# A change to a kernel

A Trainium2 kernel in Tile. Each change is traced through the code before it is run; then its result is given, and at the end why.

## The inputs

From the reference program:

~~~python
D_MODEL = 1024
BATCH = 1
SEQ = 256
DEPTH = 2
BRANCH_W = 512
N_BRANCH = 3
D_FF = 2816
MACARON_W = 0.5
EPS = 1e-6
NEG_INF = -1e30
GM_GROUPS = 4
GM_CH = BRANCH_W // GM_GROUPS
GM_CHUNK = 128
NSA_HEADS = 8
NSA_KV_GROUPS = 2
NSA_HPG = NSA_HEADS // NSA_KV_GROUPS
HEAD_DIM = 64
ROT_DIM = HEAD_DIM // 4
ROPE_THETA = 500000.0
CMP_BLOCK = 32
CMP_STRIDE = 16
CMP_HIDDEN = 2 * HEAD_DIM
SLC_BLOCK = 64
SLC_TOPK = 16
WINDOW = 512
NSA_QCHUNK = 64
FORCE_SCORE = 1e4
CONV_W = 3
A_COLS = 2 * BRANCH_W
Q_COLS = NSA_HEADS * HEAD_DIM
KV_COLS = 6 * NSA_KV_GROUPS * HEAD_DIM
NG_COLS = 3 * NSA_HEADS
C_COLS = 3 * BRANCH_W
IN_COLS = A_COLS + Q_COLS + KV_COLS + NG_COLS + C_COLS
IN_SPLITS = (A_COLS, A_COLS + Q_COLS, A_COLS + Q_COLS + KV_COLS,
             A_COLS + Q_COLS + KV_COLS + NG_COLS)
kernel_name = "hybrid_gmlp_nsa_shortconv_macaron"
_first_inputs = setup_inputs
_narrow_inputs = setup_inputs
~~~

The reference program's inputs, by name, type and shape:

~~~text
x: float32 [1, 256, 1024]
c: float32 [1, 1024]
mod_w: float32 [2, 1024, 9216]
mod_b: float32 [2, 9216]
norm_g: float32 [2, 6, 1024]
ffn_w13: float32 [2, 2, 1024, 5632]
ffn_w2: float32 [2, 2, 2816, 1024]
w_in: float32 [2, 1024, 3864]
gm_ln_g: float32 [2, 512]
gm_ln_b: float32 [2, 512]
gm_ws: float32 [2, 4, 128, 128]
gm_bs: float32 [2, 4, 128]
cmp_pe: float32 [2, 2, 32, 64]
cmp_w1: float32 [2, 2, 2048, 128]
cmp_w2: float32 [2, 2, 128, 64]
conv_w: float32 [2, 3, 512]
w_branch: float32 [2, 3, 512, 1024]
w_gate: float32 [2, 1024, 3072]
w_out: float32 [2, 1024, 1024]
~~~

## The kernel

This version passes the check below. Parts that the changes do not touch are left out, as marked.

~~~python
from collections import deque
from contextlib import ExitStack
import concourse.bass as bass
import concourse.tile as tile
from concourse import mybir
from concourse._compat import with_exitstack
from concourse.masks import make_identity
F32 = mybir.dt.float32
F32R = mybir.dt.float32r
BF16 = mybir.dt.bfloat16
AF = mybir.ActivationFunctionType
ALU = mybir.AluOpType
AX = mybir.AxisListType
PSUM = bass.MemoryType.PSUM
L = 2
S = 256
D = 1024
FF = 2816
P = 128
NT = 2
NCH = FF // 256
EPS = 1e-6
NEG = -1e30
GELU_C = 0.035677408136300125
GELU_K = 22.363860002236387
RAW_BUFS = 3
UNIT_BUFS = 8
HOLD_CH = 4
HOLD_END = 2
OUT_END = 4
OUT_AT = 3
S4 = 14
F1 = 3
F2 = (5, 6)
LAG = 2
PEND_AT = 4
MSTEP0 = (0, 1, 2, 4, 1, 2, 1, 2)
MSTEP = (2, 2, 1, 1, 1, 1, 1, 1, 1)
AFTER = (0, 0, 2, 3, 4, 5, 6, 6)
N0 = 4
S2 = 9
MIX_STEP = (2, 1, 1, 1, 0, 0, 0, 0, 1, 2, 2, 2)
N_PAIRS = L * (2 * 33 + 40 + 36)
def consts():
# ... lines 45 to 47 left out
    inv = (1.0 / (500000.0 ** (np.arange(0, 16, 2, dtype=np.float32) / 16.0))).astype(np.float32)
    ang = (pos[:, None] * inv[None, :]).astype(np.float32)
    cos, sin = np.cos(ang).astype(np.float32), np.sin(ang).astype(np.float32)
    cos16 = np.concatenate([cos, cos], 1).reshape(NT, P, 16).transpose(1, 0, 2)
    sin16 = np.concatenate([sin, sin], 1).reshape(NT, P, 16).transpose(1, 0, 2)
    q = np.arange(P)
    diag = np.where(q[None, :] <= q[:, None], 0.0, NEG).astype(np.float32)
    t = np.arange(S).reshape(NT, P).T
    end = np.arange(15) * 16 + 31
    ok = end[None, None, :] <= t[:, :, None]
    cbias = np.where(ok, 0.0, NEG).astype(np.float32)
    cone = ok.astype(np.float32)
    o["rope"] = np.concatenate([cos16.reshape(P, 32), sin16.reshape(P, 32)], 1)
    own = (np.arange(P)[:, None] // 15 == np.arange(8)[None, :]).astype(np.float32)
    o["mask"] = np.concatenate([diag, cbias.reshape(P, 30), cone.reshape(P, 30), own], 1)
    return o
@with_exitstack
def trunk(ctx: ExitStack, tc: tile.TileContext, order, x_in, c_in, wst, smalls, gmws, ng_rows, modb, lnrows, rope_c, mask_c, out):
    nc = tc.nc
    E = ctx.enter_context
    cp = E(tc.tile_pool(name="cp", bufs=1))
    rawp = E(tc.tile_pool(name="rawp", bufs=RAW_BUFS))
    wp = E(tc.tile_pool(name="wp", bufs=UNIT_BUFS))
    sp = E(tc.tile_pool(name="sp", bufs=1))
    ps_y = E(tc.tile_pool(name="ps_y", bufs=4, space=PSUM))
    ps_m = E(tc.tile_pool(name="ps_m", bufs=2, space=PSUM))
    ps_t = E(tc.tile_pool(name="ps_t", bufs=2, space=PSUM))
    V, A, G, T = nc.vector, nc.scalar, nc.gpsimd, nc.tensor
    def s4(name, shape=(P, NT, 512), dt=F32):
        return sp.tile(list(shape), dt, name=name, tag="s4", bufs=S4)
    def s2(name, shape=(P, NT, 256), dt=F32):
        return sp.tile(list(shape), dt, name=name, tag="s2", bufs=S2)
    def yt_tile(name, shape, dt=F32R):
        return sp.tile(list(shape), dt, name=name, tag="s4", bufs=S4)
    def sm(name, shape, bufs=4):
        return sp.tile(list(shape), F32, name=name, tag=name, bufs=bufs)
    def y_tile(name, n=2):
        return [ps_y.tile([P, 512], F32, name=name, tag="y") for _ in range(n)]
    def m_tile(name):
        return ps_m.tile([P, 512], F32, name=name, tag="m")
    def t_tile(name):
        return ps_t.tile([P, 512], F32, name=name, tag="t")
    sizes = [("cT", 8), ("ngT", L * 3 * 8), ("mbT", L * 6 * 8), ("conv", L * 12), ("pe", L * 32), ("bs", L * 4), ("cw2", L * 256)]
    tot = sum(n for _, n in sizes)
    sml = cp.tile([P, tot], F32, name="sml")
    early = 8 + L * 3 * 8 + L * 6 * 8
    crow1 = s4("crow1", (1, D))
    nc.sync.dma_start(crow1, c_in)
    nc.sync.dma_start(sml[:, :early], smalls[:, :early])
    view, at = {}, 0
    for n, w in sizes:
        view[n] = sml[:, at : at + w]
        at += w
    x_t = [cp.tile([P, D], F32, name=f"x{t}") for t in range(NT)]
    rope = cp.tile([P, 2, NT, 16], F32, name="rope")
    mask = cp.tile([P, 196], F32, name="mask")
    ident = cp.tile([P, P], F32, name="ident")
    make_identity(nc, ident)
    ones_r = cp.tile([P, P], F32R, name="ones_r")
    G.memset(ones_r.bitcast(F32), 1.0)
    mhalf = cp.tile([P, 16], F32, name="mhalf")
    G.memset(mhalf, -0.5)
    kcB = cp.tile([P, 2, 30], F32, name="kcB")
    G.memset(kcB, 0.0)
    cact = cp.tile([P, 8], F32, name="cact")
    cth = cp.tile([P, 8], F32, name="cth")
    A.activation(cth, view["cT"], AF.Tanh, scale=0.5)
    V.scalar_tensor_tensor(out=cact, in0=cth, scalar=1.0, in1=view["cT"], op0=ALU.add, op1=ALU.mult)
    V.tensor_scalar(cact, cact, 0.5, None, op0=ALU.mult)
    crow2 = s4("crow2", (1, D))
    A.activation(crow2, crow1, AF.Tanh, scale=0.5)
    V.scalar_tensor_tensor(out=crow2, in0=crow2, scalar=1.0, in1=crow1, op0=ALU.add, op1=ALU.mult)
    V.tensor_scalar(crow2, crow2, 0.5, None, op0=ALU.mult)
    crow = cp.tile([P, D], F32, name="crow")
    for h in range(2):
        pt = t_tile("crow")
        T.matmul(pt, lhsT=ones_r[0:1].bitcast(F32), rhs=crow2[:, h * 512 : (h + 1) * 512], start=True, stop=True)
        A.activation(crow[:, h * 512 : (h + 1) * 512], pt, AF.Copy)
    def load(desc, cols=2048):
        i = len(order)
        order.append(desc)
        raw = rawp.tile([P, 2048], F32, name="raw", tag="raw")
        nc.sync.dma_start(raw[:, :cols], wst[i, :, :cols])
        return raw
    def units(desc, width=1024):
        raw = load(desc, 2 * width)
        res = []
        for u in range(2):
            hi = wp.tile([P, 1024], F32R, name="hi", tag="hi")
            lo = wp.tile([P, 1024], F32R, name="lo", tag="lo")
            src = raw[:, u * width : (u + 1) * width]
            A.activation(hi[:, :width], src, AF.Copy)
            V.tensor_tensor(lo[:, :width], src, hi[:, :width].bitcast(F32), ALU.subtract)
            res.append((hi, lo))
        return res
    def mm3(o, xh, xl, wh, wl, start, stop):
        T.matmul(o, lhsT=xh, rhs=wh, start=start, stop=False)
        T.matmul(o, lhsT=xh, rhs=wl, start=False, stop=False)
        T.matmul(o, lhsT=xl, rhs=wh, start=False, stop=stop)
    def rows(ap2, n):
        return bass.AP(tensor=ap2.tensor, offset=ap2.offset, ap=[[0, P], [1, n]])
    mods = {}
    def mod_cols(l, i):
        raw_c = cp.tile([P, 8, 2], F32, name="mraw", tag="mraw", bufs=2)
        o = cp.tile([P, 8, 2], F32, name="mcol", tag="mcol", bufs=2)
        mods[(l, i)] = o
        mb = view["mbT"][:, (l * 3 + i) * 16 : (l * 3 + i + 1) * 16].rearrange("p (j k) -> p k j", j=2)
        for k in range(8):
# ... lines 156 to 161 left out
            if k < 7:
                yield
        if not (l == 0 and i == 0):
            V.tensor_tensor(o, raw_c, mb, ALU.add)
            V.scalar_tensor_tensor(out=o[:, :, 1], in0=o[:, :, 1], scalar=1.0, in1=view["ngT"][:, (l * 3 + i) * 8 : (l * 3 + i + 1) * 8], op0=ALU.add, op1=ALU.mult)
        yield
    def mod_gate(l, i):
        acc = s4("acc", (P, D))
        G.memset(acc, 0.0)
        G.dma_start(acc[0:1, :], modb[l, 3 * i + 2])
        for h in range(4):
# ... lines 173 to 176 left out
            if h < 3:
                yield
        o = cp.tile([P, D], F32, name="gate", tag="gate", bufs=1)
        nc.sync.dma_start(o, rows(ng_rows[l, i], D))
        ah, al = s4("ah", (P, D), F32R), s4("al", (P, D), F32R)
        A.activation(ah, acc, AF.Copy)
        V.tensor_tensor(al, acc, ah.bitcast(F32), ALU.subtract)
        yield
        for h in range(2):
            pt = t_tile("modg")
            hs = slice(h * 512, (h + 1) * 512)
            T.matmul(pt, lhsT=ones_r, rhs=ah[:, hs], start=True, stop=False)
            T.matmul(pt, lhsT=ones_r, rhs=al[:, hs], start=False, stop=True)
            V.scalar_tensor_tensor(out=o[:, hs], in0=pt, scalar=1.0 if i == 1 else 0.5, in1=o[:, hs], op0=ALU.mult, op1=ALU.mult)
        mods[(l, i, "g")] = o
        yield
    jobs = deque()
    def mod_step(n=1):
        for _ in range(n):
            while jobs:
                try:
                    next(jobs[0])
                    break
                except StopIteration:
                    jobs.popleft()
    def mod_all():
        while jobs:
            mod_step()
    def rstd(name, ss, n):
        v = sm(name + "v", [P, 2])
        V.tensor_scalar(v[:, 0:1], ss[:, 0:1], 1.0 / n, EPS, op0=ALU.mult, op1=ALU.add)
        V.scalar_tensor_tensor(out=v[:, 1:2], in0=ss[:, 1:2], scalar=1.0 / n, in1=v[:, 0:1], op0=ALU.mult, op1=ALU.add)
        r = sm(name + "r", [P, 1])
        G.tensor_tensor(r, v[:, 1:2], mhalf[:, 0:1], ALU.pow)
        return r
    def square(src, ss):
        j = cp.tile([P, 512], BF16, name="junk", tag="junk", bufs=2)
        A.activation(j, src, AF.Square, accum_out=ss)
    halves = [slice(0, 512), slice(512, 1024)]
    def post(t, y, g):
        ss = sm("ssy", [P, 2])
        u = s4("u", (P, D))
        for i, h in enumerate(halves):
            square(y[i], ss[:, i : i + 1])
            if i == 0:
                V.tensor_tensor(u[:, h], y[i], g[:, h], ALU.mult)
        r = rstd("ry", ss, D)
        V.tensor_tensor(u[:, h], y[i], g[:, h], ALU.mult)
        for h in halves:
            V.scalar_tensor_tensor(out=x_t[t][:, h], in0=u[:, h], scalar=r, in1=x_t[t][:, h], op0=ALU.mult, op1=ALU.add)
    def norm(t):
        ss = sm("ssx", [P, 2])
        for i, h in enumerate(halves):
            square(x_t[t][:, h], ss[:, i : i + 1])
        r = rstd("rx", ss, D)
        xn = s4("xn", (P, D))
        for h in halves:
            V.tensor_scalar(xn[:, h], x_t[t][:, h], r, None, op0=ALU.mult)
        return xn
    def modulate(t, xn, hT, mc):
        h32 = s4("h32", (P, 8, P))
        for hh in range(2):
            pt = t_tile("xT")
            for i in range(4):
                k = 4 * hh + i
                T.transpose(out=pt[:, i * P : (i + 1) * P], in_=xn[:, k * P : (k + 1) * P], identity=ident)
            for i in range(4):
                k = 4 * hh + i
# ... lines 245 to 252 left out
    def hT_tiles():
        return [cp.tile([P, 8, S], F32R, name=f"hT{i}", tag=f"hT{i}", bufs=1) for i in range(2)]
    def proj_steps(o, t, hT, us, width, kpu=2):
        n = len(us) * kpu
        for k in range(n):
            hi, lo = us[k // kpu]
            c = (k % kpu) * width
            ts = slice(t * P, (t + 1) * P)
            mm3(o, hT[0][:, k, ts], hT[1][:, k, ts], hi[:, c : c + width], lo[:, c : c + width], k == 0, k == n - 1)
            yield
    def proj(*args):
        for _ in proj_steps(*args):
            pass
# ... lines 266 to 285 left out
    def first_two(ps, us, widths, hT, pend):
        for t in range(NT):
            for i in range(2):
                for k, _ in enumerate(proj_steps(ps(i, t), t, hT, us[i], widths[i])):
                    if t == 0 and i == 1 and k == PEND_AT:
                        pend()
    def ffn(l, f, hT, pend, nxt):
        hid = {}
        def chunk_units(j):
            return units(("w13", l, f, j, 0)) + units(("w13", l, f, j, 1))
        def gate_t(t, pm, st):
            if t == 0:
                st["h"] = s2("ht")
            h = st["h"][:, t]
            A.activation(h, pm[:, :256], AF.Tanh, scale=0.5)
            V.scalar_tensor_tensor(out=h, in0=h, scalar=1.0, in1=pm[:, :256], op0=ALU.add, op1=ALU.mult)
            V.tensor_tensor(h, h, pm[:, 256:], ALU.mult)
        def chunk_end(j):
            pt = t_tile("hT")
            for t in range(NT):
                for k in range(2):
                    T.transpose(out=pt[:, k * S + t * P : k * S + (t + 1) * P], in_=st[j]["h"][:, t, k * P : (k + 1) * P], identity=ident)
            o = s4("hid", (P, 2, 512), F32R)
            A.activation(o[:, 0], pt, AF.Copy, scale=0.5)
            V.scalar_tensor_tensor(out=o[:, 1], in0=pt, scalar=0.5, in1=o[:, 0].bitcast(F32), op0=ALU.mult, op1=ALU.subtract)
            hid[j] = o
        y = [None, None]
        w2 = {}
        def down_t(js, t):
            if js[0] == 0:
                y[t] = y_tile("yf")
            for n, ns in enumerate(halves):
                for j in js:
                    for k in range(2):
                        kt = 2 * j + k
                        hi, lo = w2[j][k]
                        c = slice(k * S + t * P, k * S + (t + 1) * P)
                        mm3(y[t][n], hid[j][:, 0, c], hid[j][:, 1, c], hi[:, ns], lo[:, ns], kt == 0, kt == 2 * NCH - 1)
        def down(j):
            w2[j] = units(("w2", l, f, j))
            for t in range(NT):
                down_t([j], t)
# ... lines 328 to 365 left out
        def ps(i, t):
            if (i, t) == (0, 1):
                gate_t(0, pms[0, 0], st[0])
            if (i, t) == (1, 1):
                gate_t(0, pms[1, 0], st[1])
            pms[i, t] = m_tile("gu")
            return pms[i, t]
# ... lines 373 to 400 left out
        def held(t, part):
            if part == 0:
                down_t([first_held], t)
                if t == 0:
                    chunk_end(NCH - 1)
                for j in range(first_held + 1, NCH - HOLD_END):
                    down_t([j], t)
            else:
                down_t(range(NCH - HOLD_END, NCH), t)
        return finish(held, y, mods[(l, 2 * f, "g")], nxt)
    def transposed(src, name):
        for h in range(2):
            pt = t_tile(name)
            for i in range(2):
                for t in range(NT):
                    T.transpose(out=pt[:, i * S + t * P : i * S + (t + 1) * P], in_=src[:, t, (2 * h + i) * P : (2 * h + i + 1) * P], identity=ident)
            yield h, pt.rearrange("p (a b) -> p a b", a=2)
    def mixing(l, hT, pend, nxt):
        def in_units(lo_c, n):
            return units(("in", l, ((lo_c, n),), 0)) + units(("in", l, ((lo_c, n),), 1))
        def chunk_steps(evac, us, name, width=512, src=None, kpu=2, ts=range(NT)):
            for t, o in zip(ts, y_tile(name, len(ts))):
                yield from proj_steps(o[:, :width], t, src or hT, us, width, kpu)
                evac(t, o)
        def gelu2(o, xx, p):
            A.activation(p, xx, AF.Square)
            V.scalar_tensor_tensor(out=p, in0=p, scalar=GELU_K, in1=xx, op0=ALU.add, op1=ALU.mult)
            A.activation(p, p, AF.Tanh, scale=GELU_C)
            V.scalar_tensor_tensor(out=o, in0=p, scalar=1.0, in1=xx, op0=ALU.add, op1=ALU.mult)
        KV = 1024 + 512
# ... lines 431 to 434 left out
        cB = (kv[1], kv[3], kv[5])
        merged, rest = [None, None], []
        def bulk():
            def run(us, name, evac, hooks, **kw):
                for k, _ in enumerate(chunk_steps(evac, us, name, **kw)):
                    if k in hooks:
                        hooks[k]()
                    yield
            h2 = s4("h2")
            yield from run(in_units(C0 + 512, 512), "cg", lambda t, p: A.activation(h2[:, t], p, AF.Copy), {})
            yield from run(in_units(C0 + 1024, 512), "xt", lambda t, p: V.tensor_tensor(h2[:, t], h2[:, t], p, ALU.mult), {})
            mod_step(MIX_STEP[4])
            h2T, cv = s4("h2T", (P, 4, S)), s4("cv", (P, 4, S))
            def conv():
                for h, pt in transposed(h2, "h2t"):
                    A.activation(h2T[:, 2 * h : 2 * h + 2], pt, AF.Copy)
                for k in range(4):
                    w = [view["conv"][:, (l * 4 + k) * 3 + i : (l * 4 + k) * 3 + i + 1] for i in range(3)]
                    V.tensor_scalar(cv[:, k], h2T[:, k], w[2], None, op0=ALU.mult)
                    V.scalar_tensor_tensor(out=cv[:, k, 1:], in0=h2T[:, k, : S - 1], scalar=w[1], in1=cv[:, k, 1:], op0=ALU.mult, op1=ALU.add)
                    V.scalar_tensor_tensor(out=cv[:, k, 2:], in0=h2T[:, k, : S - 2], scalar=w[0], in1=cv[:, k, 2:], op0=ALU.mult, op1=ALU.add)
            bg = s4("bg")
            yield from run(in_units(C0, 512), "bg", lambda t, p: A.activation(bg[:, t], p, AF.Copy), {6: conv})
            yT[2] = [s4("yTc", (P, 4, S), F32R) for _ in range(2)]
            def gated():
                for h, pt in transposed(bg, "bgt"):
                    hs = slice(2 * h, 2 * h + 2)
                    V.tensor_tensor(cv[:, hs], cv[:, hs], pt, ALU.mult)
                    A.activation(yT[2][0][:, hs], cv[:, hs], AF.Copy)
                    V.tensor_tensor(yT[2][1][:, hs], cv[:, hs], yT[2][0][:, hs].bitcast(F32), ALU.subtract)
            mod_step(MIX_STEP[5])
            ws = s2("ws", (P, 4, P))
            nc.sync.dma_start(ws, gmws[l])
            G.affine_select(out=ws, in_=ws, pattern=[[0, 4], [1, P]], compare_op=ALU.is_ge, fill=0.0, base=0, channel_multiplier=-1)
            wsh, wsl = s2("wsh", (P, 4, P), F32R), s2("wsl", (P, 4, P), F32R)
            A.activation(wsh, ws, AF.Copy)
            V.tensor_tensor(wsl, ws, wsh.bitcast(F32), ALU.subtract)
            ln = s4("ln", (P, 2, 512))
            nc.sync.dma_start(ln.rearrange("p a b -> p (a b)"), rows(lnrows[l], 1024))
            v2, vh, vl = s4("v2"), s4("vh", dt=F32R), s4("vl", dt=F32R)
            def normed(t, p):
                o = v2[:, t]
                gelu2(o, p, o)
                st, mv = sm("bst", [P, 6], bufs=2), sm("mv", [P, 2], bufs=2)
                V.bn_stats(out=st, in_=o)
                V.bn_aggr(out=mv, in_=st)
                vr = sm("lnr", [P, 1], bufs=2)
                V.tensor_scalar(vr, mv[:, 1:2], 0.25, EPS, op0=ALU.mult, op1=ALU.add)
                G.tensor_tensor(vr, vr, mhalf[:, 0:1], ALU.pow)
                V.tensor_scalar(vr, vr, 0.5, None, op0=ALU.mult)
                V.tensor_scalar(o, o, mv[:, 0:1], vr, op0=ALU.subtract, op1=ALU.mult)
                V.tensor_tensor(o, o, ln[:, 0], ALU.mult)
                V.tensor_tensor(o, o, ln[:, 1], ALU.add)
                A.activation(vh[:, t], o, AF.Copy)
                V.tensor_tensor(vl[:, t], o, vh[:, t].bitcast(F32), ALU.subtract)
            yield from run(in_units(512, 512), "v", normed, {6: gated})
            mod_step(MIX_STEP[6])
            u2, gp = s4("u2"), s4("gp")
            yield from run(in_units(0, 512), "u", lambda t, p: gelu2(u2[:, t], p, gp[:, t]), {})
            mod_step(MIX_STEP[7])
            ya = s4("ya")
            yT[0] = [s4("yTa", (P, 4, S), F32R) for _ in range(2)]
            def spatial():
                sv = [p.rearrange("p (b n c) -> p b n c", b=2, n=2)[:, i] for p in y_tile("sv") for i in range(2)]
                for g in range(4):
                    gs = slice(g * P, (g + 1) * P)
                    mm3(sv[g], wsh[:, g], wsl[:, g], vh[:, :, gs], vl[:, :, gs], True, True)
                for g in range(4):
                    gs = slice(g * P, (g + 1) * P)
                    V.scalar_tensor_tensor(out=ya[:, :, gs], in0=sv[g], scalar=view["bs"][:, l * 4 + g : l * 4 + g + 1], in1=u2[:, :, gs], op0=ALU.add, op1=ALU.mult)
            def spatial_t():
                for h, pt in transposed(ya, "yat"):
                    hs = slice(2 * h, 2 * h + 2)
                    A.activation(yT[0][0][:, hs], pt, AF.Copy, scale=0.5)
                    V.scalar_tensor_tensor(out=yT[0][1][:, hs], in0=pt, scalar=0.5, in1=yT[0][0][:, hs].bitcast(F32), op0=ALU.mult, op1=ALU.subtract)
            def gate(b, n, hooks):
                th = s4("th")
                us = units(("gate", l, b, n, 0)) + units(("gate", l, b, n, 1))
                yield from run(us, "gt", lambda t, p: A.activation(th[:, t], p, AF.Tanh, scale=0.5), hooks)
                return th
            def branch(b, n, th, first, hooks, ts=range(NT)):
                if first:
                    merged[n] = th
                def add(t, p):
                    V.scalar_tensor_tensor(out=th[:, t], in0=th[:, t], scalar=1.0, in1=p, op0=ALU.add, op1=ALU.mult)
                    if not first:
                        V.tensor_tensor(merged[n][:, t], merged[n][:, t], th[:, t], ALU.add)
                us = units(("br", l, b, n))
                yield from run(us, "br", add, hooks, src=yT[b], ts=ts)
                if len(ts) < NT:
                    rest.append(chunk_steps(add, us, "br", src=yT[b], ts=(1,)))
            th = yield from gate(2, 0, {10: spatial})
            yield from branch(2, 0, th, True, {4: spatial_t})
            mod_step(MIX_STEP[8])
            for i, (b, n) in enumerate(((2, 1), (0, 0), (0, 1))):
                th = yield from gate(b, n, {})
                yield from branch(b, n, th, b == 2, {})
                mod_step(MIX_STEP[9 + i])
            ths = []
            for n in range(2):
                th = yield from gate(1, n, {})
                ths.append(th)
            mod_all()
            yield "b"
            yield from branch(1, 0, ths[0], False, {})
            yield from branch(1, 1, ths[1], False, {1: lambda: merged_t(0, 0), 3: lambda: merged_t(0, 1)}, (0,))
        fg = bulk()
        at_b = []
        def fill(n):
            for _ in range(n):
                if at_b:
                    return
                if next(fg) == "b":
                    at_b.append(1)
        uA = units(("in", l, cA, 0), 816) + units(("in", l, cA, 1), 816)
        uq = in_units(1024, 512)
        p_a, p_q = y_tile("kva"), y_tile("q")
        first_two(lambda i, t: (p_a, p_q)[i][t][:, : (408, 512)[i]], (uA, uq), (408, 512), hT, pend)
        mod_step(MIX_STEP[0])
        def twice(o, src, n):
            A.activation(o, src.rearrange("p (b d) -> p b d", d=64).unsqueeze(2).to_broadcast([P, n, 2, 64]), AF.Copy)
        krot = s4("krot", (P, NT, 4, 2, 64))
        kvc = s4("kvc", (P, NT, 4, 2, 64))
        sg = sm("sg", [P, NT, 8, 3], bufs=1)
        for t in range(NT):
            twice(krot[:, t], p_a[t][:, 0:256], 4)
            twice(kvc[:, t, 0:2], p_a[t][:, 256:384], 2)
            A.activation(sg[:, t].rearrange("p h b -> p (h b)"), p_a[t][:, 384:408], AF.Tanh, scale=0.5)
        V.tensor_scalar(sg, sg, 0.5, 0.5, op0=ALU.mult, op1=ALU.add)
        qraw = s4("qraw", (P, NT, 8, 64))
        for t in range(NT):
            A.activation(qraw[:, t].rearrange("p h d -> p (h d)"), p_q[t], AF.Copy)
        uB = units(("in", l, cB, 0), 768) + units(("in", l, cB, 1), 768)
        qT = s4("qT", (P, 4, S))
        kTh, kTl = s4("kTh", (P, 4, S), F32R), s4("kTl", (P, 4, S), F32R)
        kc2 = s4("kc2", (P, 4, S))
        G.memset(kTl[64:128].bitcast(F32), 0.0)
        def query_t():
            for h, pt in transposed(qraw.rearrange("p t h d -> p t (h d)"), "qt"):
                A.activation(qT[:, 2 * h : 2 * h + 2], pt, AF.Copy)
        def rotate(buf):
            mc, ms = s2("mc", (P, NT, 8, 16)), s2("ms", (P, NT, 8, 16))
            cs = [rope[:, i].unsqueeze(2).to_broadcast([P, NT, 8, 16]) for i in range(2)]
            V.tensor_tensor(mc, buf[:, :, :, 0:16], cs[0], ALU.mult)
            V.tensor_tensor(ms, buf[:, :, :, 0:16], cs[1], ALU.mult)
            V.tensor_tensor(buf[:, :, :, 0:8], mc[:, :, :, 0:8], ms[:, :, :, 8:16], ALU.subtract)
            V.tensor_tensor(buf[:, :, :, 8:16], mc[:, :, :, 8:16], ms[:, :, :, 0:8], ALU.add)
        def key_t(src, h):
            pt = t_tile("kt")
            p3 = pt.rearrange("p (a b) -> p a b", a=2)
            for i in range(2):
                for t in range(NT):
                    T.transpose(out=p3[:, i, t * P : (t + 1) * P], in_=src[:, t, 2 * h + i].rearrange("p a d -> p (a d)"), identity=ident)
            hs = slice(2 * h, 2 * h + 2)
            if src is krot:
                A.activation(kTh[:, hs], p3, AF.Copy)
                V.tensor_tensor(kTl[0:64, hs], p3[0:64], kTh[0:64, hs].bitcast(F32), ALU.subtract)
            else:
                A.activation(kc2[0:64, hs], p3[0:64], AF.Copy)
                A.activation(kc2[64:128, hs, 0 : S - 1], p3[64:128, :, 1:S], AF.Copy)
        def split_q(t):
            qhl = s4("qhl", (P, 8, 2, 64), F32R)
            A.activation(qhl[:, :, 0], qraw[:, t], AF.Copy)
            V.tensor_tensor(qhl[:, :, 1], qraw[:, t], qhl[:, :, 0].bitcast(F32), ALU.subtract)
            return qhl
        def query_hl(qhl):
            o = s4("qhT", (P, 8, P), F32R)
            for h in range(2):
                pt = t_tile("qht")
                for i in range(4):
                    T.transpose(out=pt[:, i * P : (i + 1) * P], in_=qhl[:, 4 * h + i].rearrange("p a d -> p (a d)").bitcast(F32), identity=ident)
                A.activation(o[:, 4 * h : 4 * h + 4].rearrange("p h q -> p (h q)"), pt, AF.Copy)
            return o
        vd = s4("vd", (P, NT, 4, 2, 64), F32R)
        def keys(t, p):
            twice(kvc[:, t, 2:4], p[:, 0:128], 2)
            pv = p[:, 128:384].rearrange("p (n d) -> p n d", n=4)
            A.activation(vd[:, t, :, 0], pv, AF.Copy)
            V.tensor_tensor(vd[:, t, :, 1], pv, vd[:, t, :, 0].bitcast(F32), ALU.subtract)
        rotate(krot.rearrange("p t h i d -> p t (h i) d"))
        for k, _ in enumerate(chunk_steps(keys, uB, "kvb", 384)):
            if k == 3:
                query_t()
                rotate(qraw)
                mod_step(MIX_STEP[1])
            if k == 6:
                key_t(kvc, 0)
            if k == 9:
                key_t(krot, 0)
                mod_step(MIX_STEP[2])
            if k == 12:
                key_t(krot, 1)
        mod_step(MIX_STEP[3])
        qhl = split_q(0)
        w1s = [load(("cw1", l, kind)) for kind in range(2)]
        fill(F1)
        key_t(kvc, 1)
        qhT = [query_hl(qhl), None]
        vc = sp.tile([120, 2, 64], F32R, name="vc", tag="vc", bufs=1)
        hid = []
        for kind in range(2):
            w1 = w1s[kind]
            blk = s2("blk", (P, 16, 2, 15))
            src = kc2[:, 2 * kind]
            src = bass.AP(tensor=src.tensor, offset=src.offset, ap=[src.ap[0], [2, 16], [S, 2], [16, 15]])
            pe = view["pe"][:, (l * 2 + kind) * 16 : (l * 2 + kind + 1) * 16]
            pe = pe.unsqueeze(2).unsqueeze(3).to_broadcast([P, 16, 2, 15])
            V.tensor_tensor(blk, src, pe, ALU.add)
            if kind == 1:
                fill(F1)
            ph = m_tile("ph")
            for k in range(16):
                T.matmul(ph[:30, :P], lhsT=blk[:, k].rearrange("p g n -> p (g n)"), rhs=w1[:, k * P : (k + 1) * P], start=k == 0, stop=k == 15)
            gg, g2 = sm("cgp", [30, P], bufs=1), sm("cg2", [30, P], bufs=2)
            gelu2(g2, ph[:30, :P], gg)
            hid.append(g2)
        qhl = split_q(1)
        fill(F1)
        h30 = []
        for g2 in hid:
            pg = t_tile("pg")
            T.transpose(out=pg[:, :30], in_=g2, identity=ident[:30, :30])
            x = sm("h30", [P, 30], bufs=2)
            A.activation(x, pg[:, :30], AF.Copy)
            h30.append(x)
        fill(F1)
        w2 = [view["cw2"][:, (l * 2 + kind) * P : (l * 2 + kind + 1) * P] for kind in range(2)]
        po = t_tile("po")
        T.matmul(po[:, :30], lhsT=w2[0], rhs=h30[0], start=True, stop=True)
        for i in range(2):
            rs = slice(64 * i, 64 * i + 64)
            A.activation(kcB[rs, :, 15 * i : 15 * i + 15], po[rs, :30].rearrange("p (g n) -> p g n", g=2), AF.Copy, scale=0.5)
        h120 = s2("h120", (P, 2, 4, 15))
        A.activation(h120, h30[1].rearrange("p (g n) -> p g n", g=2).unsqueeze(2).to_broadcast([P, 2, 4, 15]), AF.Copy)
        po = t_tile("po")
        T.matmul(po[0:120, :64], lhsT=h120.rearrange("p g h n -> p (g h n)"), rhs=w2[1][:, :64], start=True, stop=True)
        A.activation(vc[:, 0], po[0:120, :64], AF.Copy, scale=0.5)
        V.scalar_tensor_tensor(out=vc[:, 1], in0=po[0:120, :64], scalar=0.5, in1=vc[:, 0].bitcast(F32), op0=ALU.mult, op1=ALU.subtract)
        fill(F1)
        pcv = m_tile("pc")[:, :240].rearrange("p (t h n) -> p t h n", t=NT, h=8)
        for t in range(NT):
            for hp in range(4):
                T.matmul(pcv[:, t, 2 * hp : 2 * hp + 2].rearrange("p h n -> p (h n)"), lhsT=qT[:, hp, t * P : (t + 1) * P], rhs=kcB[:, hp // 2], start=True, stop=True)
        pc = sm("pcs", [P, NT, 8, 15], bufs=1)
        cbias = mask[:, 128:158].rearrange("p (t n) -> p t n", t=NT)
        cone = mask[:, 158:188].rearrange("p (t n) -> p t n", t=NT)
        for t in range(NT):
            V.scalar_tensor_tensor(out=pc[:, t], in0=pcv[:, t], scalar=0.125, in1=cbias[:, t : t + 1].to_broadcast([P, 8, 15]), op0=ALU.mult, op1=ALU.add)
        cmx = sm("cmx", [P, NT, 8], bufs=1)
        V.tensor_reduce(cmx, pc, axis=AX.X, op=ALU.max)
        V.tensor_tensor(pc, pc, cmx.unsqueeze(3).to_broadcast([P, NT, 8, 15]), ALU.subtract)
        A.activation(pc, pc, AF.Exp)
        csum = sm("csum", [P, NT, 8], bufs=1)
        V.tensor_reduce(csum, pc, axis=AX.X, op=ALU.add)
        V.tensor_tensor(pc, pc, cone.unsqueeze(2).to_broadcast([P, NT, 8, 15]), ALU.mult)
# ... lines 690 to 692 left out
        yT[1] = [s4("yTb", (P, 4, S), F32R) for _ in range(2)]
        khv = kTh.rearrange("p (b g) n -> p b g n", b=2)
        klv = kTl.rearrange("p (b g) n -> p b g n", b=2)
        pcs, pTs, prs = {}, {}, {}
        def scores(t, h):
            g, nk = h // 4, (t + 1) * P
            sc = m_tile("sc")[:, : 2 * nk].rearrange("p (b n) -> p b n", b=2)
            T.matmul(sc, lhsT=qhT[t][:, h], rhs=khv[:, :, g, :nk], start=True, stop=False)
            T.matmul(sc, lhsT=qhT[t][:, h], rhs=klv[:, :, g, :nk], start=False, stop=True)
            dg = sc[:, :, t * P : nk]
            V.tensor_tensor(dg, dg, mask[:, 0:128].unsqueeze(1).to_broadcast([P, 2, P]), ALU.add)
            mx, nsum = sm("mx", [P, 2]), sm("nsum", [P, 2])
            V.tensor_reduce(mx, sc, axis=AX.X, op=ALU.max)
            V.tensor_scalar(mx, mx, -0.125, None, op0=ALU.mult)
            pr = s2("pr", (P, 2, nk))
            for br in range(2):
                A.activation(pr[:, br], sc[:, br], AF.Exp, scale=0.125, bias=mx[:, br : br + 1], accum_out=nsum[:, br : br + 1])
            V.reciprocal(nsum, nsum)
            V.tensor_tensor(nsum, nsum, sg[:, t, h, 1:3], ALU.mult)
            V.tensor_scalar(pr[:, 0], pr[:, 0], nsum[:, 0:1], None, op0=ALU.mult)
            A.activation(pr[:, 1], pr[:, 1], AF.Copy, scale=nsum[:, 1:2])
            prs[t, h] = pr
        def weights_t(t, h):
            nk = (t + 1) * P
            if h % 2 == 0:
                pTs[t, h // 2] = [s4("pT", (P, 2 * (t + 1), 2, P), F32R) for _ in range(2)]
            pT = pTs[t, h // 2]
            tp = t_tile("pt")
            prf = prs.pop((t, h)).rearrange("p b n -> p (b n)")
            for n in range(2 * (t + 1)):
                T.transpose(out=tp[:, n * P : (n + 1) * P], in_=prf[:, n * P : (n + 1) * P], identity=ident)
            src = tp[:, : 2 * nk].rearrange("p (n q) -> p n q", q=P)
            A.activation(pT[0][:, :, h % 2], src, AF.Copy)
            V.tensor_tensor(pT[1][:, :, h % 2], src, pT[0][:, :, h % 2].bitcast(F32), ALU.subtract)
        def cmp_t(t):
            tp = t_tile("pct")[0:120, :P]
            T.transpose(out=tp, in_=pc[:, t].rearrange("p h n -> p (h n)"), identity=ident)
            w = s2("cw", (P, 2, P), F32R)[0:120]
            A.activation(w[:, 0], tp, AF.Copy)
            V.tensor_tensor(w[:, 1], tp, w[:, 0].bitcast(F32), ALU.subtract)
            own = mask[0:120, 188:196].unsqueeze(2).to_broadcast([120, 8, P])
            o = [s4("pcw", (P, 8, P), F32R)[0:120] for _ in range(2)]
            for i, x in enumerate(o):
                V.tensor_tensor(x, w[:, i].bitcast(F32).unsqueeze(1).to_broadcast([120, 8, P]), own, ALU.mult)
            pcs[t] = o
        def values(t, hp):
            g, nb = hp // 2, t + 1
            po = m_tile("pv")[:, :256]
            hs = slice(2 * hp, 2 * hp + 2)
            pT = pTs.pop((t, hp))
            pairs = [(vc, [x[:, hs].rearrange("p h q -> p (h q)") for x in pcs[t]])]
            for n in range(2 * nb):
                br, kt = n // nb, n % nb
                pairs.append((vd[:, kt, 2 * br + g], [x[:, n].rearrange("p h q -> p (h q)") for x in pT]))
            for n, (v, (ph, pl)) in enumerate(pairs):
                if n > 0:
                    T.matmul(po[0:64], lhsT=v[:, 0], rhs=pl, start=False, stop=False)
                T.matmul(po, lhsT=v.rearrange("p a d -> p (a d)"), rhs=ph, start=n == 0, stop=n == 2 * nb)
                if n == 0:
                    T.matmul(po[0:64], lhsT=v[:, 0], rhs=pl, start=False, stop=False)
            ts = slice(t * P, (t + 1) * P)
            hi, lo = [x[:, hp, ts] for x in yT[1]]
            od = sm("od", [P, P], bufs=2)
            A.activation(hi[0:64], po[0:64, 0:P], AF.Copy)
            A.activation(od[64:128], po[0:64, P:256], AF.Copy)
            A.activation(od[0:64], po[64:128, 0:P], AF.Copy)
            A.activation(hi[64:128], od[64:128], AF.Copy)
            V.tensor_tensor(lo[0:64], po[0:64, 0:P], hi[0:64].bitcast(F32), ALU.subtract)
            V.tensor_tensor(lo[64:128], od[64:128], hi[64:128].bitcast(F32), ALU.subtract)
            V.tensor_tensor(lo[0:64], lo[0:64].bitcast(F32), od[0:64], ALU.add)
            V.tensor_tensor(lo[64:128], lo[64:128].bitcast(F32), po[64:128, P:256], ALU.add)
        heads = [(t, h) for t in range(NT) for h in range(8)]
        for i in range(len(heads) + 4):
            if i < len(heads):
                t, h = heads[i]
                scores(t, h)
                fill(F2[t])
                if h == 0:
                    cmp_t(t)
                if (t, h) == (0, 4):
                    qhT[1] = query_hl(qhl)
            if 0 <= i - LAG < len(heads):
                weights_t(*heads[i - LAG])
                fill(F2[heads[i - LAG][0]])
            j = i - LAG - 1
            if 0 <= j < len(heads) and heads[j][1] % 2 == 1:
                values(heads[j][0], heads[j][1] // 2)
        fill(1000)
        mT = [[yt_tile("mT", [P, 4, S]) for _ in range(2)] for _ in range(2)]
        def merged_t(n, t):
            pt = t_tile("mt")
            for i in range(4):
                T.transpose(out=pt[:, i * P : (i + 1) * P], in_=merged[n][:, t, i * P : (i + 1) * P], identity=ident)
            pv = pt.rearrange("p (a b) -> p a b", a=4)
            hi, lo = [x[:, :, t * P : (t + 1) * P] for x in mT[n]]
            A.activation(hi, pv, AF.Copy, scale=0.5)
            V.scalar_tensor_tensor(out=lo, in0=pv, scalar=0.5, in1=hi.bitcast(F32), op0=ALU.mult, op1=ALU.subtract)
        for _ in fg:
            pass
        wo = []
        for h in range(4):
            wo += units(("out", l, h))
        y = [y_tile("yo"), None]
        def out_steps(t, ks):
            ts = slice(t * P, (t + 1) * P)
            for n, ns in enumerate(halves):
                for k in ks:
                    hi, lo = mT[k // 4]
                    mm3(y[t][n], hi[:, k % 4, ts], lo[:, k % 4, ts], wo[k][0][:, ns], wo[k][1][:, ns], k == 0, k == 7)
        def down(t, part):
# ... lines 803 to 815 left out
            else:
                out_steps(1, range(OUT_END, 8))
        return finish(down, y, mods[(l, 1, "g")], nxt)
    for t in range(NT):
        nc.sync.dma_start(x_t[t], x_in[0, t * P : (t + 1) * P, :])
    jobs.append(mod_cols(0, 0))
    hT, pend = hT_tiles(), None
    for l in range(L):
        if l > 0:
# ... lines 825 to 831 left out
        hT, pend = mixing(l, hT, pend, (l, 2))
        jobs.append(mod_gate(l, 2))
        if l + 1 < L:
            jobs.append(mod_cols(l + 1, 0))
        hT, pend = ffn(l, 1, hT, pend, (l + 1, 0) if l + 1 < L else None)
def pack(inp, order):
    import numpy as np
    st = np.zeros((N_PAIRS, P, 2048), np.float32)
    def put(i, blocks):
        at = 0
        for b in blocks:
            st[i, :, at : at + b.shape[1]] = b
            at += b.shape[1]
    def kt(w, k):
        return w[k * P : (k + 1) * P]
    for i, d in enumerate(order):
        kind, l = d[0], d[1]
        if kind == "w13":
            w, j = inp["ffn_w13"][l, d[2]], d[3]
            cols = [(256 * j, 256), (FF + 256 * j, 256)]
            put(i, [kt(w, k)[:, c : c + n] for k in range(4 * d[4], 4 * d[4] + 4) for c, n in cols])
        elif kind == "w2":
            put(i, [kt(inp["ffn_w2"][l, d[2]], 2 * d[3] + k) for k in range(2)])
        elif kind == "in":
            w = inp["w_in"][l]
            put(i, [kt(w, k)[:, c : c + n] for k in range(4 * d[3], 4 * d[3] + 4) for c, n in d[2]])
        elif kind == "gate":
            w, c = inp["w_gate"][l], D * d[2] + 512 * d[3]
            put(i, [kt(w, k)[:, c : c + 512] for k in range(4 * d[4], 4 * d[4] + 4)])
        elif kind == "br":
            put(i, [kt(inp["w_branch"][l, d[2]], k)[:, 512 * d[3] : 512 * d[3] + 512] for k in range(4)])
        elif kind == "out":
            put(i, [kt(inp["w_out"][l], 2 * d[2] + k) for k in range(2)])
        elif kind == "cw1":
            put(i, [kt(inp["cmp_w1"][l, d[2]], k) for k in range(16)])
        elif kind == "mod":
            put(i, [kt(inp["mod_w"][l], 2 * d[3] + k)[:, D * d[2] : D * d[2] + D] for k in range(2)])
        else:
            w = inp["mod_w"][l]
            put(i, [w[:, D * (3 * d[2] + j) + P * d[3] : D * (3 * d[2] + j) + P * d[3] + P].T for j in range(2)])
    return st
def kernel(**inputs):
    import numpy as np
    import concourse.bacc as _bacc
    from concourse.bass_utils import run_bass_kernel_spmd as _run
    inp = {k: np.ascontiguousarray(v) for k, v in inputs.items()}
    arrays = {"x_dram": inp["x"], "c_dram": inp["c"]}
# ... lines 879 to 897 left out
    aps = {k: nc.dram_tensor(k, a.shape, F32, kind="ExternalInput").ap() for k, a in arrays.items()}
    wst = nc.dram_tensor("w_dram", (N_PAIRS, P, 2048), F32, kind="ExternalInput").ap()
    out = nc.dram_tensor("out_0_dram", (1, S, D), F32, kind="ExternalOutput").ap()
    order = []
    with tile.TileContext(nc) as tc:
        trunk(tc, order, aps["x_dram"], aps["c_dram"], wst, aps["smalls_dram"], aps["gmws_dram"], aps["ng_dram"], aps["modb_dram"], aps["ln_dram"], aps["rope_dram"], aps["mask_dram"], out)
    assert len(order) == N_PAIRS
# ... lines 905 to 908 left out
~~~

## The check

Each version is built for the chip and then run in the instruction-level simulator with its race detector on. The run must end, and the outputs must be finite and agree with the reference within bounds. A version can fail by a data race, a semaphore race, a deadlock, NaN or inf, wrong values, a read of memory that it has not written, or a refusal by the build. The simulator fills memory that was never written with NaN and refuses most reads of bytes that still belong to an earlier tile. Tile gives a tile its slot at its first write; tiles of one tag take their slots in the order in which the code first writes them, while other ready work may be reordered; a deadlock over slots is found when the kernel is built. The race detector takes semaphore waits and drains, with what follows from them, as order. Queue order serves between TensorE's matmuls and transposes, except in the row-tile case below; on another engine it does not order a compute instruction's write after an earlier compute instruction's read, whatever the distance. It also counts as data races, when nothing orders them, two engines on one PSUM bank and 32-partition quadrant, reads included; two matmuls from different row tiles of one tiling mode into one bank and quadrant; and two Pool instructions in which different Q7 cores both read or both write the same 16 partitions, the cores being counted from each operand's start partition. A wait on an engine's compute instruction covers its earlier compute instructions. Most reads of SBUF or PSUM bytes last written under another tensor's name are refused, padding included.

## Change 1, to the kernel above

~~~diff
--- before.py
+++ after.py
@@ -109,6 +109,8 @@
     G.memset(mhalf, -0.5)
     kcB = cp.tile([P, 2, 30], F32, name="kcB")
     G.memset(kcB, 0.0)
+    cg = cp.tile([96, P], F32, name="cg")
+    G.memset(cg, 0.0)
     cact = cp.tile([P, 8], F32, name="cact")
     cth = cp.tile([P, 8], F32, name="cth")
     A.activation(cth, view["cT"], AF.Tanh, scale=0.5)
@@ -523,8 +525,8 @@
                 yield from run(us, "br", add, hooks, src=yT[b], ts=ts)
                 if len(ts) < NT:
                     rest.append(chunk_steps(add, us, "br", src=yT[b], ts=(1,)))
-            th = yield from gate(2, 0, {10: spatial})
-            yield from branch(2, 0, th, True, {4: spatial_t})
+            th = yield from gate(2, 0, {15: spatial})
+            yield from branch(2, 0, th, True, {6: spatial_t})
             mod_step(MIX_STEP[8])
             for i, (b, n) in enumerate(((2, 1), (0, 0), (0, 1))):
                 th = yield from gate(b, n, {})
@@ -568,7 +570,6 @@
         qT = s4("qT", (P, 4, S))
         kTh, kTl = s4("kTh", (P, 4, S), F32R), s4("kTl", (P, 4, S), F32R)
         kc2 = s4("kc2", (P, 4, S))
-        G.memset(kTl[64:128].bitcast(F32), 0.0)
         def query_t():
             for h, pt in transposed(qraw.rearrange("p t h d -> p t (h d)"), "qt"):
                 A.activation(qT[:, 2 * h : 2 * h + 2], pt, AF.Copy)
@@ -588,22 +589,21 @@
             hs = slice(2 * h, 2 * h + 2)
             if src is krot:
                 A.activation(kTh[:, hs], p3, AF.Copy)
-                V.tensor_tensor(kTl[0:64, hs], p3[0:64], kTh[0:64, hs].bitcast(F32), ALU.subtract)
+                V.tensor_tensor(kTl[:, hs], p3, kTh[:, hs].bitcast(F32), ALU.subtract)
             else:
                 A.activation(kc2[0:64, hs], p3[0:64], AF.Copy)
                 A.activation(kc2[64:128, hs, 0 : S - 1], p3[64:128, :, 1:S], AF.Copy)
-        def split_q(t):
-            qhl = s4("qhl", (P, 8, 2, 64), F32R)
-            A.activation(qhl[:, :, 0], qraw[:, t], AF.Copy)
-            V.tensor_tensor(qhl[:, :, 1], qraw[:, t], qhl[:, :, 0].bitcast(F32), ALU.subtract)
-            return qhl
-        def query_hl(qhl):
+        def query_hl(t):
             o = s4("qhT", (P, 8, P), F32R)
-            for h in range(2):
-                pt = t_tile("qht")
-                for i in range(4):
-                    T.transpose(out=pt[:, i * P : (i + 1) * P], in_=qhl[:, 4 * h + i].rearrange("p a d -> p (a d)").bitcast(F32), identity=ident)
-                A.activation(o[:, 4 * h : 4 * h + 4].rearrange("p h q -> p (h q)"), pt, AF.Copy)
+            pt = t_tile("qht")
+            for i in range(4):
+                T.transpose(out=pt[:, i * P : (i + 1) * P], in_=qraw[:, t, 2 * i : 2 * i + 2].rearrange("p a d -> p (a d)"), identity=ident)
+            pv = pt.rearrange("p (a q) -> p a q", a=4)
+            ov = o.rearrange("p (a i) q -> p a i q", i=2)
+            for i in range(2):
+                r, s = slice(64 * i, 64 * i + 64), slice(64 - 64 * i, 128 - 64 * i)
+                A.activation(ov[r, :, i], pv[r], AF.Copy)
+                V.tensor_tensor(ov[s, :, i], pv[r], ov[r, :, i].bitcast(F32), ALU.subtract)
             return o
         vd = s4("vd", (P, NT, 4, 2, 64), F32R)
         def keys(t, p):
@@ -625,38 +625,38 @@
             if k == 12:
                 key_t(krot, 1)
         mod_step(MIX_STEP[3])
-        qhl = split_q(0)
         w1s = [load(("cw1", l, kind)) for kind in range(2)]
         fill(F1)
         key_t(kvc, 1)
-        qhT = [query_hl(qhl), None]
+        qhT = [query_hl(0), None]
         vc = sp.tile([120, 2, 64], F32R, name="vc", tag="vc", bufs=1)
-        hid = []
+        blks = []
         for kind in range(2):
-            w1 = w1s[kind]
-            blk = s2("blk", (P, 16, 2, 15))
+            blk = s2("blk", (P, 16, 32))
+            G.memset(blk[:, :, 30:32], 0.0)
             src = kc2[:, 2 * kind]
             src = bass.AP(tensor=src.tensor, offset=src.offset, ap=[src.ap[0], [2, 16], [S, 2], [16, 15]])
             pe = view["pe"][:, (l * 2 + kind) * 16 : (l * 2 + kind + 1) * 16]
             pe = pe.unsqueeze(2).unsqueeze(3).to_broadcast([P, 16, 2, 15])
-            V.tensor_tensor(blk, src, pe, ALU.add)
-            if kind == 1:
-                fill(F1)
-            ph = m_tile("ph")
-            for k in range(16):
-                T.matmul(ph[:30, :P], lhsT=blk[:, k].rearrange("p g n -> p (g n)"), rhs=w1[:, k * P : (k + 1) * P], start=k == 0, stop=k == 15)
-            gg, g2 = sm("cgp", [30, P], bufs=1), sm("cg2", [30, P], bufs=2)
-            gelu2(g2, ph[:30, :P], gg)
-            hid.append(g2)
-        qhl = split_q(1)
+            V.tensor_tensor(blk[:, :, 0:30].rearrange("p k (g n) -> p k g n", g=2), src, pe, ALU.add)
+            blks.append(blk)
+            fill(F1)
+        ph = m_tile("ph")
+        for k in range(0, 16, 2):
+            for j in range(4):
+                c = k + j % 2
+                T.matmul(ph[32 * j : 32 * j + 32, :P], lhsT=blks[j // 2][:, c], rhs=w1s[j // 2][:, c * P : (c + 1) * P], start=k == 0, stop=k == 14, tile_position=(0, 32 * j), skip_group_check=True)
+        odd = sm("cgp", [96, P], bufs=1)
+        for r in (0, 64):
+            A.activation(odd[r : r + 32], ph[r + 32 : r + 64, :P], AF.Copy)
+            V.tensor_tensor(cg[r : r + 32], ph[r : r + 32, :P], odd[r : r + 32], ALU.add)
+        gelu2(cg, cg, odd)
         fill(F1)
-        h30 = []
-        for g2 in hid:
-            pg = t_tile("pg")
-            T.transpose(out=pg[:, :30], in_=g2, identity=ident[:30, :30])
-            x = sm("h30", [P, 30], bufs=2)
-            A.activation(x, pg[:, :30], AF.Copy)
-            h30.append(x)
+        pg = t_tile("pg")
+        T.transpose(out=pg[:, :96], in_=cg, identity=ident[:96, :96])
+        h96 = sm("h30", [P, 96], bufs=1)
+        A.activation(h96, pg[:, :96], AF.Copy)
+        h30 = [h96[:, 0:30], h96[:, 64:94]]
         fill(F1)
         w2 = [view["cw2"][:, (l * 2 + kind) * P : (l * 2 + kind + 1) * P] for kind in range(2)]
         po = t_tile("po")
@@ -770,7 +770,7 @@
                 if h == 0:
                     cmp_t(t)
                 if (t, h) == (0, 4):
-                    qhT[1] = query_hl(qhl)
+                    qhT[1] = query_hl(1)
             if 0 <= i - LAG < len(heads):
                 weights_t(*heads[i - LAG])
                 fill(F2[heads[i - LAG][0]])
~~~

### Trace

1. The diff, hunk by hunk.
- New `cg` [96, 128] F32 in `cp`, zeroed once by Pool.
- Hooks move: `spatial` from step 10 to 15, `spatial_t` from step 4 to 6 (tags "y", "t", s4).
- The Pool memset of `kTl[64:128]` goes.
- `key_t` writes `kTl` on all 128 partitions.
- `split_q` and the s4 tile `qhl` go. `query_hl(t)` transposes `qraw` directly, one "t" tile, and splits hi/lo across partition halves.
- `blk` becomes (P, 16, 32) with columns 30:32 zeroed. Both kinds share one `ph`, four column tiles.
- `cgp` becomes `odd` [96, 128]. `gelu2(cg, cg, odd)`, one transpose, `h96`.
- `query_hl(1)` at head (0, 4) reads `qraw`.

2. Do the hooks still fire, in order? `gate` has 4 units, kpu 2, so n = 8 steps per t and k runs 0..15. Hook 15 fires after the last matmul group of t = 1, before `evac(1, o)` is traced. `branch` has 2 units, n = 4, k runs 0..7, so 6 exists. `spatial` (writes `ya`) still precedes `spatial_t` (reads `ya`), and `yT[0]` is first read in branch (0, 0), later.

3. Slots of tag "y" (4). At hook 15 both "gt" tiles exist and `y_tile("sv")` adds two: 4 at most. The earlier "u" tiles are released by their gelu. In VectorE and ScalarE order the sv readers come before evac of gt[1], and they need only the sv matmuls, which have slots. The "br" tiles then take gt[0]'s slot and the next one freed. No cycle forms.

4. Layout of the new `qhT`. Transpose i takes heads 2i, 2i+1, so `pv[0:64, a]` is head 2a and `pv[64:128, a]` is head 2a+1. `ov[p, a, i]` is head 2a+i.
- i = 0: r = 0:64, s = 64:128. Even heads hold hi on 0:64, lo on 64:128.
- i = 1: r = 64:128, s = 0:64. Odd heads hold hi on 64:128, lo on 0:64.
All 128 partitions of all 8 heads are written. The subtract reads `pv[r]` (PSUM) and `ov[r]` (SBUF) from the same start partition and writes 64 partitions at the other half. It has one SBUF input, so the hang clause on two SBUF inputs cannot apply. Whether the builder accepts a VectorE output at 64 from inputs at 0, the Trainium skill does not say; starts are quadrant aligned. ScalarE and VectorE on one bank are serialized by Tile.

5. Do the scores survive? `krot` holds each key twice (`twice`), so `kTh` is kh on both halves and now `kTl` is kl on both halves. Matmul 1 gives (qh + ql)·kh, matmul 2 gives (qh + ql)·kl, whichever half holds hi. The former zero half only dropped ql·kl. Who writes `kTl` before `scores`? `key_t(krot, 0)` writes hs 0:2 and `key_t(krot, 1)` hs 2:4, all partitions and 256 columns, so the removed memset leaves no gap.

6. `qraw` lifetime. `rotate(qraw)` is traced at k == 3, before both `query_hl` calls, so rotated values are read, as `split_q` read them. `qraw` now lives until head (0, 4); formerly it ended at `split_q(1)` and `qhl` lived until that point. Before `split_q(1)` the old code briefly held both. The s4 live count is equal or lower at every point, except that `bulk` allocations shift with step 2; `ya` and `yT[0]` are first written later, which shortens their lives. The full count of 14 depends on lines left out (`finish`, `mod_gate`) and is not formed.

7. `blk`. 16·32·4 = 2048 B, equal to the s2 slot (2·256·4). Pool writes columns 30:32 on 128 partitions from partition 0; VectorE writes 0:30. All 32 columns are written under that name. Two `blk` tiles now live together across `fill(F1)`; `bulk` is there in "cg" steps (fills of 3, 3, 3), which take no s2 tile, and 9 slots exist. The two Pool memsets both start at partition 0, so cores map alike.

8. Raw slots (3). `w1s` holds two until the `ph` matmuls. Fill trace: the first `fill(3)` loads two raws for `in_units(C0+512)` through the third slot, each released by its casts. Steps 1..16 need no further load; fills before `ph` total 9. No load waits on `ph` in a cycle. Count of `fill(F1)`: one more than before (inside the loop twice, formerly once), harmless to order.

9. The `ph` accumulation. k = 0: j = 0..3 with c = 0, 1, 0, 1, outputs at partitions 0, 32, 64, 96, `start` true each. k = 14: c = 14, 15, `stop` true. The Trainium skill, "PSUM — Partial Sum Buffer", states that a first matmul clears bits only on the quadrants it writes, and groups in different quadrants of one bank are independent. Each group owns one quadrant. All use row tile 0 with K = 128, so no row-tile collision; column position 32j matches the output start. Quadrants 0+1 sum kind 0 (even and odd c), 2+3 kind 1. Rows 30, 31 are zero. Column tile 96 is listed as a legal start in the Trainium skill, "TensorE: Matmul & The Clock Gate".

10. Fold. r = 0: `odd[0:32]` ← `ph[32:64]`, `cg[0:32]` = `ph[0:32]` + `odd[0:32]`. r = 64: `odd[64:96]` ← `ph[96:128]`, `cg[64:96]` likewise. The reads of `odd` here are on written partitions. `odd[32:64]` is unwritten so far.

11. `gelu2(o=cg, xx=cg, p=odd)`. First `A.activation(p, xx, Square)` writes all 96 partitions of `odd`, so 32:64 is written before it is read. It reads `cg[32:64]`, written by `G.memset(cg, 0.0)`. With xx = 0: p = 0, (0+K)·0 = 0, tanh 0 = 0, o = (0+1)·0 = 0, so the zeros persist for layer 1. `o` aliases `xx` only in the last instruction, elementwise at identical addresses. Both SBUF inputs start at partition 0.

12. Transpose: `cg` [96, 128] with `ident[:96, :96]` gives `pg[:, :96]`, all written. `h30[0]` = columns 0:30 (kind 0), `h30[1]` = 64:94 (kind 1), in (g n) order as before. `h96` with bufs 1 is reread by the `po` matmul and the `h120` copy; layer 1 waits on them.

13. Space per partition. `cg` +512 B; `cg2` (2·512 B) goes, −1024 B; `cgp` stays 512 B; `h30` 384 B against 2·120 B. Net is negative.

14. Weighing. No fault is shown by the printed lines. The riskiest new read is `cg[32:64]` and `odd[32:64]` in `gelu2`, closed by `G.memset(cg, 0.0)` and the full-width Square. Remaining risks are a builder refusal of the cross-half VectorE write or the 96 column tile, and an s4 deadlock from the moved hooks. The forecast is a pass.

Verdict before the run: it passes the check (chance of passing: 77 in 100).

### Result

The version deadlocked.

~~~text
DeadlockException: Deadlock detected!
Tile gate_4493 (needed by I-4494, InstDMACopy from kernel.py::182) is waiting for a slot of tag 'gate' (without tag= or offset=, a tile's tag is its name) of pool 'cp' (bufs=1); all of that tag's slots are held by gate_2002.
Tile ya_2812 (needed by I-2937, InstTensorScalarPtr from kernel.py::506) is waiting for a slot of tag 's4' of pool 'sp' (bufs=14); all of that tag's slots are held by kTh_1917, kTl_1918, pT_2910, pT_2911, pcw_2906, pcw_2907, qhT_2543, th_2815, u2_2679, vd_1920, yTb_2251, yTb_2252, yTc_2492, yTc_2493.
Tile br_3143 (needed by I-3145, InstMatmult from kernel.py::146) is waiting for a slot of tag 'y' of pool 'ps_y' (bufs=4); all of that tag's slots are held by gt_3052, gt_3053, sv_2923, sv_2924.
Tile sc_3352 (needed by I-3353, InstMatmult from kernel.py::700) is waiting for a slot of tag 'm' of pool 'ps_m' (bufs=2); all of that tag's slots are held by pv_3151, pv_3332.
Tile hi_3407 (needed by I-3409, InstActivation from kernel.py::141) is waiting for a slot of tag 'hi' (without tag= or offset=, a tile's tag is its name) of pool 'wp' (bufs=8); all of that tag's slots are held by hi_3135, hi_3139, hi_3220, hi_3224, hi_3230, hi_3234, hi_3316, hi_3320.
Tile raw_3583 (needed by I-3584, InstDMACopy from kernel.py::132) is waiting for a slot of tag 'raw' (without tag= or offset=, a tile's tag is its name) of pool 'rawp' (bufs=3); all of that tag's slots are held by raw_3405, raw_3415, raw_3501.
If the tiles on a line above must be live at the same time, raise bufs= for their tag or give some of them another tag.
  line 902, in kernel: with tile.TileContext(nc) as tc:
~~~

## Trying a fix

`ya_2812` finds all 14 `s4` slots held. The six `fill(F1)` calls make 18 steps; with F2 = (5, 6), the fill after `scores(1, 0)` ends at step 94. Gate (2, 0) covers steps 81 to 96, so `{15: spatial}` falls on step 96, behind `cmp_t(1)` and `weights_t(0, 6)`: `pcw_2906`, `pcw_2907`, `pT_2910` and `pT_2911` are first written ahead of `ya`. The pair `pT` needs `weights_t(0, 7)`, whose `t` tile follows the transposes of `ya` in `spatial_t`: a cycle. Before the change, 15 steps and hook 10 gave step 91, the last before `cmp_t(1)`. One repair is to return `ya` to that fill. Hook 13 is step 94, again its last; it keeps the delay that the added fill permits. `spatial_t`, step 103, stays before `weights_t(0, 7)` as formerly.

~~~diff
--- before.py
+++ after.py
@@ -526,5 +526,5 @@
                 if len(ts) < NT:
                     rest.append(chunk_steps(add, us, "br", src=yT[b], ts=(1,)))
-            th = yield from gate(2, 0, {15: spatial})
+            th = yield from gate(2, 0, {13: spatial})
             yield from branch(2, 0, th, True, {6: spatial_t})
             mod_step(MIX_STEP[8])
~~~

With hook 13, `ya` is first written before `pcw` of t = 1 and `pT` of head (0, 6), the order of the passing version, and it releases `u2` before those four tiles need slots. Later `th` tiles also fall in the same fills as formerly. The `s4` margin stays thin around `yTa`, and the build has not yet reached the race and value checks of the column tiles and the cross-half writes; a pass is likelier than not. Chance of passing: 77 in 100.

The patched version passed the check.

The pass confirms that `{13: spatial}` breaks the cycle; the patched version was not run on a chip. The patch cures the fault for the check: `ya` is first written before the tiles that blocked it. It gives up two of the five steps by which the change delayed `spatial`. Hooks 10 to 12 fall in the same fill and are untried. The column tiles and cross-half writes passed together, with no run of either alone.

## Why change 1 failed

The rule is the check's: tiles of one tag are first written in code order, so a tile that waits for a slot must find a holder whose last use does not depend on that tile or on one queued behind it. The passing kernel was protected by position: 15 steps from five fills, 70 from trips 0 to 7 and 6 more end exactly at hook 10.

On a chip. The build stops while the instructions are being ordered, so no program exists and nothing reaches a chip.

The trace in hindsight. Step 6 stopped short at "`ya` and `yT[0]` are first written later, which shortens their lives". It checked `ya`'s own life, not which s4 tiles get ahead of its first write, nor that `u2`, `vh` and `vl`, which `spatial` reads, live longer. It declined the count because of left-out lines, yet the tiles that fill the tag here come from printed `s4(...)` calls.

Mapping the moved hook onto the head loop (80 + 16 against 18 + 70 + 6) would have placed it after `cmp_t(1)` and `weights_t(0, 6)`.

Step 3 is false: the sv readers "need only the sv matmuls" overlooks the slot for `ya`, so "No cycle forms" fails.

Step 8 called the extra `fill(F1)` "harmless to order". It shifts `bulk` by 3 steps, which makes 13 the counterpart of the old 10.

Step 14 listed an s4 deadlock as a risk without counting it. The other hunks stand unchanged in the patched version, which passes.

To carry over. When a hook index or a `fill` count changes in a generator interleaved with another loop, convert the hook to an absolute step and see which tiles of the same tag are now first written before it. Then count the holders there against `bufs` and check that one can be released without the waiting tile or a tile queued behind it.
